# A change to a kernel

A Trainium2 kernel in Tile. Each change is traced through the code before it is run; then its result is given, and at the end why.

## The inputs

From the reference program:

~~~python
D_MODEL = 1024
BATCH = 1
SEQ = 256
DEPTH = 2
CONV_WIDTH = D_MODEL
CONV_TAPS = 3
RWKV_HEAD_DIM = 64
RWKV_WIDTH = D_MODEL
RWKV_HEADS = RWKV_WIDTH // RWKV_HEAD_DIM
RWKV_DECAY_LORA = max(32, int(round(1.8 * D_MODEL ** 0.5 / 32)) * 32)
RWKV_AAA_LORA = max(32, int(round(1.8 * D_MODEL ** 0.5 / 32)) * 32)
RWKV_MV_LORA = max(32, int(round(1.3 * D_MODEL ** 0.5 / 32)) * 32)
RWKV_GATE_LORA = max(32, int(round(0.6 * D_MODEL ** 0.8 / 32)) * 32)
RWKV_GN_EPS = 1e-5 * RWKV_HEAD_DIM
RWKV_COLS = 3 * RWKV_WIDTH + RWKV_DECAY_LORA + RWKV_AAA_LORA + RWKV_GATE_LORA
DILATED_GROUPS = ((128, 1), (512, 4), (2048, 16))
N_DIL_GROUPS = len(DILATED_GROUPS)
ATTN_HEADS_PER_GROUP = 8
ATTN_HEAD_DIM = 64
ATTN_WIDTH = N_DIL_GROUPS * ATTN_HEADS_PER_GROUP * ATTN_HEAD_DIM
ATTN_OUT_WIDTH = ATTN_HEADS_PER_GROUP * ATTN_HEAD_DIM
ATTN_BLOCK = 128
ROT_DIM = ATTN_HEAD_DIM // 4
ROPE_THETA = 500000.0
N_EXPERTS = 16
N_EXPERT_GROUPS = 4
TOP_K = 2
LN_EPS = 1e-5
~~~

The reference program's inputs, by name, type and shape:

~~~text
x: float32 [1, 256, 1024]
positions: int32 [1, 256]
ln_in_g: float32 [1024]
ln_in_b: float32 [1024]
w_in: float32 [2, 1024, 14112]
conv_w: float32 [2, 3, 1024]
rwkv_mu: float32 [2, 3360]
rwkv_w0: float32 [2, 1024]
rwkv_w2: float32 [2, 64, 1024]
rwkv_a0: float32 [2, 1024]
rwkv_a2: float32 [2, 64, 1024]
rwkv_g2: float32 [2, 160, 1024]
rwkv_v0: float32 [1, 1024]
rwkv_v1: float32 [1, 1024, 32]
rwkv_v2: float32 [1, 32, 1024]
rwkv_k_k: float32 [2, 1024]
rwkv_k_a: float32 [2, 1024]
rwkv_r_k: float32 [2, 16, 64]
rwkv_lnx_g: float32 [2, 1024]
rwkv_lnx_b: float32 [2, 1024]
p_a: float32 [2, 1024, 1024]
p_b: float32 [2, 1024, 1024]
p_c: float32 [2, 512, 1024]
w_o: float32 [2, 1024, 1024]
ln1_g: float32 [2, 1024]
ln1_b: float32 [2, 1024]
w_router: float32 [1024, 16]
router_bias: float32 [16]
w_gate: float32 [2, 16, 1024, 512]
w_up: float32 [2, 16, 1024, 512]
w_down: float32 [2, 16, 512, 1024]
ln2_g: float32 [2, 1024]
ln2_b: float32 [2, 1024]
~~~

## The kernel

This version passes the check below. Parts that the changes do not touch are left out, as marked.

~~~python
import math
import numpy as np
import concourse.bass as bass
import concourse.tile as tile
from concourse import mybir
F32 = mybir.dt.float32
F32R = mybir.dt.float32r
I32 = mybir.dt.int32
AF = mybir.ActivationFunctionType
ALU = mybir.AluOpType
AX = mybir.AxisListType
PSUM = bass.MemoryType.PSUM
D = 1024
S = 256
DEPTH = 2
KC = D // 128
NE = 16
CAP = 64
ALPHA = (2 * DEPTH) ** 0.25
LN_EPS = 1e-5
GN_EPS = 1e-5 * 64
C_DECAY = math.exp(-0.5)
GROUPS = ((128, 1), (512, 4), (2048, 16))
NEG = -1e30
FAR = 10000.0
O_GATE, O_CONV, O_RWKV, O_ATTN = 0, 3072, 6144, 9504
def _cm(v):
    return np.ascontiguousarray(v.reshape(-1, 128).T)
def _constants():
# ... lines 30 to 44 left out
    t = np.arange(64)
    out["blk"] = (p[:, None] // 64 == p[None] // 64).astype(np.float64)
    out["tri"] = (p[:, None] < p[None]).astype(np.float64)
    out["ones"] = np.ones((128, 128))
    out["alpha"] = ALPHA * np.eye(128)
    am = []
    for window, d in GROUPS:
        i = (128 + p)[:, None]
        j = np.arange(256)[None]
        ok = (j <= i) & ((i - j) % d == 0) & (i - j <= window)
        am.append(np.where(ok, 0.0, NEG))
    out["amask"] = np.concatenate(am, axis=1)
    out["place"] = np.broadcast_to(t[None] - FAR, (128, 64))
    inv = np.float32(500000.0) ** (-np.arange(0, 16, 2, dtype=np.float32) / np.float32(16))
    out["invf"] = np.broadcast_to(inv.astype(np.float64), (128, 8))
    out["before"] = np.broadcast_to(np.where(np.tril(np.ones((4, 4)), -1), -1e-37, 0.0).reshape(1, 16), (128, 16))
    mixer = ("scanm", "zmask", "lev", "eye32", "blk", "amask")
    off, cols = {}, ([], [])
    for k, v in out.items():
        i = int(k in mixer)
        off[k] = (i, sum(c.shape[1] for c in cols[i]), v.shape[1])
        cols[i].append(v.astype(np.float32))
    return off, [np.ascontiguousarray(np.concatenate(c, axis=1)) for c in cols]
_PCOLS = [("mu_r", 8), ("mu_k", 8), ("mu_v", 8), ("mu_l", 3), ("k_a", 8), ("w0", 8), ("a0", 8), ("v0", 8), ("k_k", 8),
          ("r_k", 8), ("lnx_g", 8), ("lnx_b", 8), ("conv", 24), ("lx_g", 8), ("lx_b", 8), ("l1_g", 8), ("l1_b", 8)]
_POFF = {}
# ... lines 71 to 74 left out
NPC = _n
NDV = _POFF["k_k"]
NPAR = 2 * NPC + KC * NE + NE
STAGES = [(name, j) for stages in ("wave 0", "conv 0123", "wave 1", "attn 0", "wave 2", "attn 1", "wave 3", "p_a 0123", "p_c 0123")
# ... lines 79 to 81 left out
    def wave(j):
        return [("w_in", O_RWKV + i * 1024 + 256 * j, 0) for i in range(3)]
    def attn(hh):
        return [("w_in", O_ATTN + i * 1536 + g * 512 + hh * 256, 1) for g in range(3) for i in range(3)]
    def under(name, j):
        i = 0 if name == "p_a" else 2
        return [("w_in", O_GATE + i * 1024 + 256 * j, 0), (name, 256 * j, 1 if name == "p_c" else 0)]
# ... lines 89 to 100 left out
def _layout(inp):
# ... lines 102 to 126 left out
    def tiles(w, c, rows):
        k = w.shape[0] // 128
        t = w[:, c:c + 256].reshape(k, 128, 256).transpose(1, 0, 2)
        if rows:
            return [t[:, o:o + 4].reshape(128, 1024) for o in range(0, k, 4)]
        return [t[:, :, o:o + 128].reshape(128, 1024) for o in (0, 128)]
    wm, wl = [], []
    for l in range(DEPTH):
        w = f["w_in"][l]
        src = {n: f[n][l] for n in ("w_in", "p_a", "p_b", "p_c", "w_o")}
        wm.append(np.stack([t for n, c, rows in _order() for t in tiles(src[n], c, rows)]))
        lora = np.concatenate([w[:, O_RWKV + 3072:O_RWKV + 3360], f["rwkv_v1"][max(l - 1, 0)]], axis=1)
        wl.append(np.concatenate([lora[:, a:b].reshape(KC, 128, b - a).transpose(1, 0, 2).reshape(128, KC * (b - a))
                                  for a, b in ((0, 128), (128, 208), (208, 320))], axis=1))
    arr["wm"] = np.stack(wm)
    arr["wl"] = np.stack(wl)
    lo = np.zeros((DEPTH, 4, 128, 4, 256), np.float32)
    for l in range(DEPTH):
        for j in range(4):
            c = slice(256 * j, 256 * j + 256)
            lo[l, j, :64, 0] = f["rwkv_w2"][l][:, c]
            lo[l, j, 64:, 0] = f["rwkv_a2"][l][:, c]
# ... lines 149 to 153 left out
    for n in ("w_gate", "w_up"):
        w = f[n].reshape(DEPTH, NE, 4, 2, 128, 512).transpose(0, 1, 2, 4, 3, 5)
        we.append(w.reshape(DEPTH, NE, 4, 128, 1024))
    w = f["w_down"].reshape(DEPTH, NE, 2, 2, 128, 2, 512).transpose(0, 1, 5, 2, 4, 3, 6)
    we.append(w.reshape(DEPTH, NE, 4, 128, 1024))
    arr["we"] = np.concatenate(we, axis=2)
    arr["norms"] = np.stack([f["ln_in_g"], f["ln_in_b"]] + [f[n][l] for l in range(DEPTH)
# ... lines 161 to 163 left out
    return {k: np.ascontiguousarray(v) for k, v in arr.items()}
N4, N2, NG, NP, NZ, NSM, NSS, AHEAD, AHEAD_E, SPLIT, NM, NT = 30, 18, 10, 2, 1, 16, 2, 5, 34, 2, 14, 17
LAG = (1, 3)
class Net:
    def __init__(self, tc, ap, out, dbg=None):
        self.tc, self.nc, self.ap, self.out, self.dbg = tc, tc.nc, ap, out, dbg
        self.n = 0
    def _t(self, tag, bufs, shape, dt, name, pool=None):
        self.n += 1
        return (pool or self.sb).tile(list(shape), dt, tag=tag, bufs=bufs, name=f"{name}_{self.n}")
    def pair(self, shape, name, dt=F32):
        return [self.t4(shape, name, dt) for _ in range(2)]
    def t4(self, shape, name, dt=F32):
        return self._t("t4", N4, shape, dt, name)
    def t2(self, shape, name, dt=F32):
        return self._t("t2", N2, shape, dt, name, self.wk)
    def tg(self, shape, name, dt=F32):
        return self._t("tg", NG, shape, dt, name)
    def tp(self, shape, name):
        return self._t("tp", NP, shape, F32, name, self.wk)
    def tz(self, shape, name):
        return self._t("tz", NZ, shape, F32, name, self.wk)
    def sm(self, shape, name, dt=F32):
        return self._t("sm", NSM, shape, dt, name)
    def bank(self, name):
        self.n += 1
        return self.ps.tile([128, 512], F32, tag="b", bufs=8, name=f"{name}_{self.n}")
    def show(self, name, ap):
        if self.dbg is not None and name in self.dbg:
            for i in range(2):
                self.nc.sync.dma_start(self.dbg[name][:, i, :], ap[i])
    def c(self, name):
        i, o, w = self.coff[name]
        if i:
            return self.cstm[:, o:o + w]
        return self.cst[:, o - 128:o - 128 + w] if o else self.ident
    def pcol(self, t, l, name, j=0, w=1):
        o = l * (NDV if t is self.dv else NPC) + _POFF[name] + j
        return t[:, o:o + w]
    def rsqrt(self, v, name, tag="sm"):
        nc = self.nc
        n = v.shape[1]
        y = self._t(tag, 4 if tag == "nr" else NSM, [128, n], F32, name + "y")
        t = self.sm([128, n], name + "t")
        nc.vector.tensor_scalar(y.bitcast(I32), v.bitcast(I32), -0.5, 1597463007.0, op0=ALU.mult, op1=ALU.add)
        for _ in range(3):
            nc.vector.tensor_tensor(t, y, y, op=ALU.mult)
            nc.vector.scalar_tensor_tensor(t, t, -0.5, v, op0=ALU.mult, op1=ALU.mult)
            nc.vector.scalar_tensor_tensor(y, t, 1.5, y, op0=ALU.add, op1=ALU.mult)
        return y
    def norm_params(self, i):
        g = self.t4([128, D], "ng")
        b = self.t4([128, D], "nb")
        n = self.ap["norms"]
        self.nc.sync.dma_start(g, n[2 * i:2 * i + 1, :].to_broadcast([128, D]))
        self.nc.sync.dma_start(b, n[2 * i + 1:2 * i + 2, :].to_broadcast([128, D]))
        return g, b
    def norm_scale(self, st):
        nc = self.nc
        mv = self.sm([128, 2, 2], "mv")
        for i in range(2):
            nc.vector.bn_aggr(mv[:, i, :], st[:, i, :, :])
        v = self.sm([128, 2], "v")
        nc.vector.tensor_scalar(v, mv[:, :, 1], LN_EPS, None, op0=ALU.add)
        r = self.rsqrt(v, "ln", "nr")
        nm = self._t("nr", 4, [128, 2], F32, "nm")
        nc.vector.scalar_tensor_tensor(nm, mv[:, :, 0], -1.0, r, op0=ALU.mult, op1=ALU.mult)
        return r, nm
    def to_cm(self, src):
        for pr in range(KC // 2):
            ps = self.bank("tr")
            for cc in range(2):
                for i in range(2):
                    self.nc.tensor.transpose(ps[:, cc * 256 + i * 128:cc * 256 + i * 128 + 128],
                                             src[i][:, (2 * pr + cc) * 128:(2 * pr + cc) * 128 + 128], self.c("ident"))
            yield pr, ps.rearrange("p (c t) -> p c t", c=2)
    def hilo(self, hi, lo, src, eng=None):
        self.nc.scalar.copy(hi, src)
        (eng or self.nc.vector).tensor_tensor(lo, src, hi.bitcast(F32), op=ALU.subtract)
    def load(self, i):
        s, _, parts = self.plan[i]
        if self.mo is not None and not parts and len(self.inmo) < NM and (self.ahead < AHEAD_E or len(self.inmo) * NT <= self.int4 * NM):
            t = self._t("mo", NM, [128, s.shape[1]], F32, "mo", self.mo)
            self.inmo.add(i)
        else:
            t = self.t4([128, s.shape[1]], "raw")
            self.int4 += 1
        self.nc.sync.dma_start(t, s)
        self.loaded[i] = t
    def load_ahead(self, i, n):
        for j in range(i, min(n + self.ahead, len(self.plan))):
            if j not in self.loaded and (j < n + AHEAD or not self.plan[j][2]):
                self.load(j)
# ... lines 257 to 271 left out
    def next_raw(self):
        self.asked += 1
        return self.raw(self.asked - 1)
    def open_pool(self, name):
        p = self.tc.tile_pool(name=name, bufs=1)
        return p, p.__enter__()
    def split_ahead(self, eng=None):
        i = self.asked
        while i < len(self.plan) and not self.plan[i][2]:
            i += 1
        while len(self.pre) <= SPLIT and i + len(self.pre) < len(self.plan) and self.plan[i + len(self.pre)][2]:
            w = self.raw(i + len(self.pre))
            hi = self.t4(w.shape, "wh", F32R)
            lo = self.t4(w.shape, "wl", F32R)
            self.hilo(hi, lo, w, eng)
            self.pre.append((hi, lo))
    def next_parts(self):
        self.split_ahead()
        self.asked += 1
        return self.pre.pop(0)
    def mm3(self, out, lh, ll, rh, rl, first, last):
        nc = self.nc
        nc.tensor.matmul(out, lh, rh, start=first, stop=False)
        nc.tensor.matmul(out, lh, rl, start=False, stop=False)
        nc.tensor.matmul(out, ll, rh, start=False, stop=last)
    def dense_w(self, x, tiles=((0, 128), (0, 128))):
        xh, xl = x
# ... lines 299 to 312 left out
    def dense_t(self, x):
        xh, xl = x
        ps = [self.bank("dt") for _ in range(2)]
        for hf in range(2):
            wh, wl = self.next_parts()
            for i in range(2):
                t = slice(128 * i, 128 * i + 128)
                for kk in range(4):
                    self.mm3(ps[i][:, 0:256], xh[hf][:, kk, t], xl[hf][:, kk, t], wh[:, kk, :], wl[:, kk, :],
                             hf + kk == 0, hf + kk == 4)
                self.pump()
        return ps
    def pump(self):
        for g in list(self.chains):
            try:
                next(g)
            except StopIteration:
                self.chains.remove(g)
    def drain_attention(self):
        while any(g.__name__ == "attention" for g in self.chains):
            self.pump()
    def drain(self):
        while self.chains:
            self.pump()
    def shift(self, ps, l, mu, j, dst, m=128, nch=2):
        nc = self.nc
        for c in range(nch):
            z = ps[:m, c * 256:c * 256 + 256]
            d = dst[:m, c, :]
            nc.scalar.activation(d, z, AF.Identity, scale=self.pcol(self.dv, l, mu, j + c)[:m])
            nc.vector.scalar_tensor_tensor(d[:, 1:], z[:, 0:255], self.pcol(self.par, l, mu, j + c)[:m], d[:, 1:],
                                           op0=ALU.mult, op1=ALU.add)
    def sig(self, t):
        self.nc.vector.tensor_scalar(t, t, 0.5, 0.5, op0=ALU.mult, op1=ALU.add)
    def wave(self, l, w, r, k, v, lo, lA, lG, lV, vf, yb):
# ... lines 348 to 351 left out
        for j in range(2):
            nc.tensor.matmul(ps[:, j * 256:j * 256 + 256], lo[0:64, 0, j * 128:j * 128 + 128], lA[0:64, :], start=True, stop=True)
        pa = self.bank("pa")
        for j in range(2):
            nc.tensor.matmul(pa[:, j * 256:j * 256 + 256], lo[64:128, 0, j * 128:j * 128 + 128], lA[64:128, :], start=True, stop=True)
        yield
        sg = self.t2([128, 2, 256], "sg")
# ... lines 359 to 368 left out
        P = self.tp([128, 8, 65], "P")
        nc.gpsimd.memset(P[:, :, 0:1], 1.0)
        nc.scalar.activation(P[:, :, 1:65], cum, AF.Exp, scale=-C_DECAY)
        nc.scalar.activation(cum, cum, AF.Exp, scale=C_DECAY)
        iP = cum
        self.sig(av)
        yield
        if l:
            pv = self.bank("pv")
            for j in range(2):
                nc.tensor.matmul(pv[:, j * 256:j * 256 + 256], lo[0:32, 3, j * 128:j * 128 + 128], lV, start=True, stop=True)
            sv = self.t2([128, 2, 256], "sv")
            for j in range(2):
                nc.scalar.activation(sv[:, j, :], pv[:, j * 256:j * 256 + 256], AF.Tanh, bias=self.pcol(self.dv, l, "v0", j0 + j), scale=0.5)
            self.sig(sv)
            dv = self.t2([128, 2, 256], "dv")
            nc.sync.dma_start(dv, vf[:, j0:j0 + 2, :])
            nc.vector.tensor_tensor(dv, dv, v, op=ALU.subtract)
            nc.vector.tensor_tensor(dv, dv, sv, op=ALU.mult)
            nc.vector.tensor_tensor(v, v, dv, op=ALU.add)
            yield
        sq = self.t2([128, 2, 256], "sq")
        kk = self.t2([128, 2, 256], "kk")
        for j in range(2):
            nc.vector.tensor_scalar(kk[:, j, :], k[:, j, :], self.pcol(par, l, "k_k", j0 + j), None, op0=ALU.mult)
        nc.scalar.activation(sq, kk, AF.Square)
        f = self.t2([128, 2, 256], "f")
        for j in range(2):
            nc.vector.tensor_scalar(f[:, j, :], av[:, j, :], self.pcol(par, l, "k_a", j0 + j), self.pcol(self.dv, l, "k_a", j0 + j),
                                    op0=ALU.mult, op1=ALU.add)
        nc.vector.tensor_tensor(k, k, f, op=ALU.mult)
        yield
        ar = self.t4([128, 2, 4, 128], "ar")
        bk = self.t4([128, 2, 4, 128], "bk")
        arv = ar.rearrange("p j (c2 par) (sl t) -> p (j c2) (par sl) t", par=2, sl=2)
        bkv = bk.rearrange("p j (c2 par) (sl t) -> p (j c2) (par sl) t", par=2, sl=2)
        Pv = P.rearrange("p (jc par) t -> p jc par t", par=2)
        iPv = iP.rearrange("p (jc par) t -> p jc par t", par=2)
        def ch(t):
            return t.rearrange("p j (c2 par t) -> p (j c2) par t", par=2, t=64)
        nc.vector.tensor_tensor(bkv[:, :, 0:4:3, :], ch(k), iPv, op=ALU.mult)
        nc.vector.scalar_tensor_tensor(arv[:, :, 1:3, :], ch(kk), -1.0, Pv[:, :, :, 0:64], op0=ALU.mult, op1=ALU.mult)
        nc.vector.tensor_tensor(kk, kk, av, op=ALU.mult)
        nc.vector.tensor_tensor(bkv[:, :, 1:3, :], ch(kk), iPv, op=ALU.mult)
        yield
        nc.vector.tensor_tensor(arv[:, :, 0:4:3, :], ch(r), Pv[:, :, :, 1:65], op=ALU.mult)
        PC = self.sm([128, 2, 4], "PC")
        nc.vector.tensor_copy(PC.rearrange("p j c -> p (j c)"), P[:, :, 64])
        nb = self.bank("nb")
        for j in range(2):
            for c in range(4):
                c2, p = divmod(c, 2)
                o = (j * 2 + c2) * 2
                nc.tensor.matmul(nb[64 - 64 * p:128 - 64 * p, o:o + 2], sq[:, j, 64 * c:64 * c + 64], self.c("blk")[:, 0:128:64], start=True, stop=True)
        n2 = self.sm([128, 2, 2, 2], "n2")
        nc.vector.tensor_scalar(n2, nb[:, 0:8].rearrange("p (j c q) -> p q j c", j=2, c=2), 1e-24, None, op0=ALU.max)
        nc.vector.reciprocal(n2, n2)
        tv = self.bank("tv")
        for c2 in range(2):
            for j in range(2):
                nc.tensor.transpose(tv[:, (c2 * 2 + j) * 128:(c2 * 2 + j) * 128 + 128], v[:, j, c2 * 128:c2 * 128 + 128], self.c("ident"))
        yield
        UV = [self.t2([128, 2, 2, 2, 64], f"UV{p}") for p in range(2)]
        for p in range(2):
            h = slice(64 * p, 64 * p + 64)
            nc.scalar.copy(UV[p][h].rearrange("p a b c d -> p (a b c d)"), tv[h, :])
        for j in range(2):
            nc.vector.scalar_tensor_tensor(f[:, j, :], r[:, j, :], self.pcol(par, l, "r_k", j0 + j), k[:, j, :],
                                           op0=ALU.mult, op1=ALU.mult)
        rk = f
        for _ in range(LAG[0]):
            yield
        Z = self.tz([128, 2, 2, 4, 128], "Z")
        zm = self.c("zmask").unsqueeze(1).to_broadcast([128, 2, 256])
        for q in range(2):
            hq = slice(64 * q, 64 * q + 64)
            for j in range(2):
                zb = self.bank("zb")
                for c in range(4):
                    nc.tensor.matmul(zb[:, c * 128:c * 128 + 128], bk[hq, j, c, :], ar[hq, j, c, :], start=True, stop=True)
                nc.vector.tensor_tensor(Z[:, q, j, :, :].rearrange("p (c2 par) t -> p c2 (par t)", par=2),
                                        zb.rearrange("p (c2 t) -> p c2 t", c2=2), zm, op=ALU.mult)
                yield
        XE = self.t2([128, 2, 8, 32], "XE")
        X, E = XE[:, 0], XE[:, 1]
        Zx = Z.rearrange("p q j (c2 par) t -> p (q j c2) (par t)", par=2)
        def strict(u, a, b):
            o = (1 - u) * 128 + u * 64
            return Zx[64 * u + a:64 * u + a + 32, :, o + b:o + b + 32]
        TF = self.t2([128, 8, 64], "TF")
        nv = n2.rearrange("p q j c -> p (q j c)")
        def scaled(d, u, a, b):
            h = slice(64 * u + a, 64 * u + a + 32)
            nc.vector.tensor_tensor(d[h], strict(u, a, b), nv[h].unsqueeze(2).to_broadcast([32, 8, 32]), op=ALU.mult)
        for u in range(2):
            for a in (0, 32):
                scaled(X, u, a, a)
        yield
        bkT = self.t4([128, 2, 4, 128], "bkT")
        for j in range(2):
            tb = self.bank("tb")
            for c in range(4):
                nc.tensor.transpose(tb[:, c * 128:c * 128 + 128], bk[:, j, c, :], self.c("ident"))
            nc.scalar.copy(bkT[:, j, :, :].rearrange("p c t -> p (c t)"), tb)
        AV = []
        for p in range(2):
            h = slice(64 * p, 64 * p + 64)
            pb = self.bank("pb")
            for q in range(2):
                for j in range(2):
                    for c2 in range(2):
                        o = ((q * 2 + j) * 2 + c2) * 64
                        nc.tensor.matmul(pb[:, o:o + 64], Z[h, q, j, 2 * c2 + p, :], UV[p][h, c2, j, q, :], start=True, stop=True)
            t = self.t2([128, 2, 2, 2, 64], f"AV{p}")
            nc.scalar.copy(t.rearrange("p a b c d -> p (a b c d)"), pb)
            AV.append(t)
        yield
        TT = self.t2([128, 2, 8, 32], "TT")
        T, Tt = TT[:, 0], TT[:, 1]
        WW = self.t2([128, 2, 8, 32], "W")
        lev = self.c("lev")
        def bc(a):
            return a.unsqueeze(1).to_broadcast([128, 8, 32])
        def flat(a):
            return a.rearrange("p i t -> p (i t)")
        def prod(lhs, rhs, name):
            b = self.bank(name)
            for i in range(8):
                for h in range(4):
                    hs = slice(32 * h, 32 * h + 32)
                    nc.tensor.matmul(b[hs, i * 32:i * 32 + 32], lhs[hs, i, :], rhs[hs, i, :], start=True, stop=True, tile_position=(32 * h, 32 * h))
            return b[:, 0:256].rearrange("p (i t) -> p i t", t=32)
        for u in range(2):
            nc.gpsimd.memset(TF[64 * u + 32:64 * u + 64, :, 0:32], 0.0)
            scaled(TF[:, :, 32:64], u, 0, 32)
        nc.vector.tensor_tensor(Tt, X, bc(lev[:, 0:32]), op=ALU.mult)
        nc.vector.tensor_tensor(Tt, Tt, bc(self.c("eye32")), op=ALU.add)
        nc.vector.transpose(flat(T), flat(Tt))
        yield
        for lv in range(1, 5):
            W = WW[:, lv % 2]
            nc.vector.tensor_tensor(E, X, bc(lev[:, 32 * lv:32 * lv + 32]), op=ALU.mult)
            b = prod(E, T, "mw")
            yield
            nc.scalar.copy(W, b)
            yield
            b = prod(Tt, W, "m")
            yield
            nc.vector.tensor_tensor(T, T, b, op=ALU.add)
            if lv < 4:
                nc.vector.transpose(flat(Tt), flat(T))
            yield
        nc.vector.transpose(flat(Tt), flat(T))
        b = self.bank("mw")
        bv = b[:, 0:256].rearrange("p (i t) -> p i t", t=32)
        for i in range(8):
            for u in range(2):
                h, g = slice(64 * u, 64 * u + 32), slice(64 * u + 32, 64 * u + 64)
                nc.tensor.matmul(bv[g, i, :], TF[h, i, 32:64], T[h, i, :], start=True, stop=True, tile_position=(64 * u, 64 * u + 32))
        yield
        W = WW[:, 1]
        for u in range(2):
            h, g = slice(64 * u, 64 * u + 32), slice(64 * u + 32, 64 * u + 64)
            nc.scalar.copy(W[g], bv[g])
            nc.vector.tensor_copy(TF[h, :, 0:32], Tt[h])
            nc.vector.tensor_copy(TF[g, :, 32:64], Tt[g])
        yield
        b = self.bank("mt")
        bv = b[:, 0:256].rearrange("p (i t) -> p i t", t=32)
        for i in range(8):
            for u in range(2):
                h, g = slice(64 * u, 64 * u + 32), slice(64 * u + 32, 64 * u + 64)
                nc.tensor.matmul(bv[h, i, :], W[g, i, :], Tt[g, i, :], start=True, stop=True, tile_position=(64 * u + 32, 64 * u))
        yield
        for u in range(2):
            h = slice(64 * u, 64 * u + 32)
            nc.vector.tensor_copy(TF[h, :, 32:64], bv[h])
        yield
        Ttv = TF.rearrange("p (q j c2) t -> p q j c2 t", q=2, j=2)
        y = self.t2([128, 2, 2, 2, 64], "y")
        St = None
        for c in range(4):
            c2, p = divmod(c, 2)
            u = 1 - p
            us, vs = slice(64 * u, 64 * u + 64), slice(64 * p, 64 * p + 64)
            GY = AV[p][:, :, :, c2, :]
            if c:
                for q in range(2):
                    hq = slice(64 * q, 64 * q + 64)
                    gb = self.bank("gb")
                    for j in range(2):
                        nc.tensor.matmul(gb[:, j * 64:j * 64 + 64], ar[hq, j, c, :], St[hq, j, :], start=True, stop=True)
                    nc.vector.tensor_tensor(GY[:, q, :, :], gb[:, 0:128].rearrange("p (j t) -> p j t", j=2), GY[:, q, :, :], op=ALU.add)
                yield
            ub = self.bank("ub")
            for j in range(2):
                for q in range(2):
                    o = (j * 2 + q) * 64
                    nc.tensor.matmul(ub[us, o:o + 64], Ttv[us, q, j, c2, :], GY[us, q, j, :], start=True, stop=True)
            nc.vector.tensor_tensor(UV[p][us, c2], ub[us, 0:256].rearrange("p (j q t) -> p j q t", j=2, q=2),
                                    n2[us, :, :, c2].rearrange("p q j -> p j q").unsqueeze(3).to_broadcast([64, 2, 2, 64]), op=ALU.mult)
            yield
            if c < 3:
                sb = self.bank("sb")
                for j in range(2):
                    for q in range(2):
                        nc.tensor.matmul(sb[64 * q:64 * q + 64, j * 64:j * 64 + 64], bkT[:, j, c, 64 * q:64 * q + 64],
                                         UV[p][:, c2, j, q, :], start=True, stop=True)
            yb_ = self.bank("yb")
            for q in range(2):
                for j in range(2):
                    o = (q * 2 + j) * 64
                    nc.tensor.matmul(yb_[vs, o:o + 64], Z[us, q, j, c, 64 * p:64 * p + 64], UV[p][us, c2, j, q, :], start=True, stop=True)
            if c < 3:
                sbv = sb[:, 0:128].rearrange("p (j t) -> p j t", j=2)
                dec = PC[:, :, c].unsqueeze(2).to_broadcast([128, 2, 64])
                Sn = self._t("ss", NSS, [128, 2, 64], F32, "S", self.wk)
                if St is None:
                    nc.vector.tensor_tensor(Sn, sbv, dec, op=ALU.mult)
                else:
                    nc.vector.tensor_tensor(Sn, sbv, St, op=ALU.add)
                    nc.vector.tensor_tensor(Sn, Sn, dec, op=ALU.mult)
                St = Sn
            nc.vector.tensor_tensor(y[vs, c2].rearrange("p j q t -> p q j t"), yb_[vs, 0:256].rearrange("p (q j t) -> p q j t", q=2, j=2),
                                    GY[vs], op=ALU.add)
            yield
        y8 = y.rearrange("p a b c t -> p (a b c) t")
        sm = self.sm([128, 8], "gs")
        nc.vector.tensor_reduce(sm, y8, axis=AX.X, op=ALU.add)
        nc.vector.tensor_scalar(sm, sm, -1.0 / 64, None, op0=ALU.mult)
        nc.vector.tensor_tensor(y8, y8, sm.unsqueeze(2).to_broadcast([128, 8, 64]), op=ALU.add)
        y2 = self.t2([128, 8, 64], "y2")
        nc.scalar.activation(y2, y8, AF.Square)
        yield
        va = self.sm([128, 8], "va")
        nc.vector.tensor_reduce(va, y2, axis=AX.X, op=ALU.add)
        nc.vector.tensor_scalar(va, va, 1.0 / 64, GN_EPS, op0=ALU.mult, op1=ALU.add)
        rs = self.rsqrt(va, "gn")
        nc.vector.tensor_tensor(y8, y8, rs.unsqueeze(2).to_broadcast([128, 8, 64]), op=ALU.mult)
        for _ in range(LAG[1]):
            yield
        bb = self.bank("bb")
        nc.tensor.matmul(bb, self.c("blk"), rk.rearrange("p j t -> p (j t)"), start=True, stop=True)
        yt = self.bank("yt")
        for j in range(2):
            for c2 in range(2):
                nc.tensor.transpose(yt[:, j * 256 + c2 * 128:j * 256 + c2 * 128 + 128], y[:, c2, j, :, :].rearrange("p q t -> p (q t)"),
                                    self.c("ident"))
        gb = self.bank("gg")
        for j in range(2):
            for i in range(2):
                nc.tensor.matmul(gb[:, j * 256:j * 256 + 256], lo[0:80, 1 + i, j * 128:j * 128 + 128], lG[:, i, :], start=(i == 0), stop=(i == 1))
        yield
        yc = self.t2([128, 2, 256], "yc")
        for j in range(2):
            nc.scalar.activation(yc[:, j, :], yt[:, j * 256:j * 256 + 256], AF.Identity,
                                 bias=self.pcol(par, l, "lnx_b", j0 + j), scale=self.pcol(par, l, "lnx_g", j0 + j))
        bo = y2.rearrange("p a t -> p (a t)").rearrange("p (j t) -> p j t", j=2)
        nc.vector.tensor_tensor(bo, bb.rearrange("p (j t) -> p j t", j=2), v, op=ALU.mult)
        yield
        nc.vector.tensor_tensor(yc, yc, bo, op=ALU.add)
        nc.vector.tensor_tensor(yb[w // 2][:, j0 % 4:j0 % 4 + 2, :], gb.rearrange("p (j t) -> p j t", j=2), yc, op=ALU.mult)
        yield
    def router_tables(self):
        nc = self.nc
        self.gw, self.gsum = [], []
        for l in range(DEPTH):
            gw = self.const.tile([128, KC, NE], F32, name=f"gw{l}")
            bw = self.tg([128, KC, NE], "bw")
            for t, n in ((gw, "l1_g"), (bw, "l1_b")):
                nc.vector.scalar_tensor_tensor(t, self.rw.rearrange("p (k e) -> p k e", e=NE), -1.0,
                                               self.pcol(self.par, l, n, 0, 8).unsqueeze(2).to_broadcast([128, KC, NE]),
                                               op0=ALU.mult, op1=ALU.mult)
            ks = self.sm([128, 2, NE], "ks")
            for i, t in enumerate((gw, bw)):
                nc.vector.tensor_reduce(ks[:, i, :], t.rearrange("p k e -> p e k"), axis=AX.X, op=ALU.add)
            b = self.bank("gs")
            nc.tensor.matmul(b[:, 0:2 * NE], self.c("ones"), ks.rearrange("p i e -> p (i e)"), start=True, stop=True)
            gsum = self.const.tile([128, 2, NE], F32, name=f"gsum{l}")
            nc.vector.tensor_copy(gsum, b[:, 0:2 * NE].rearrange("p (i e) -> p i e", i=2))
            self.gw.append(gw)
            self.gsum.append(gsum)
    def rope_tables(self):
        nc = self.nc
        pf = self.sm([128, 2], "pf")
        nc.vector.tensor_copy(pf, self.pos)
        a = self.sm([128, 2, 8], "ang")
        nc.vector.tensor_tensor(a, self.c("invf").unsqueeze(1).to_broadcast([128, 2, 8]), pf.unsqueeze(2).to_broadcast([128, 2, 8]), op=ALU.mult)
        m = self.sm([128, 2, 8], "m")
        nc.vector.tensor_scalar(m, a, 1.0 / (2 * math.pi), 12582912.0, op0=ALU.mult, op1=ALU.add)
        nc.vector.tensor_scalar(m, m, -12582912.0, None, op0=ALU.add)
        c1 = 6.28125
        c2 = float(np.float32(np.round((2 * math.pi - c1) * 2 ** 20) / 2 ** 20))
        c3 = float(np.float32(2 * math.pi - c1 - c2))
        for cc in (c1, c2, c3):
            nc.vector.scalar_tensor_tensor(a, m, -cc, a, op0=ALU.mult, op1=ALU.add)
        nc.vector.tensor_scalar(a, a, 3.1415925, -3.1415925, op0=ALU.min, op1=ALU.max)
        self.sin = self.const.tile([128, 2, 8], F32, name="sin")
        self.nsin = self.const.tile([128, 2, 8], F32, name="nsin")
        self.cos = self.const.tile([128, 2, 16], F32, name="cos")
# ... lines 669 to 674 left out
    def attention(self, hh, g, q, k, v, st, yc):
        nc = self.nc
        T = []
        for t, name in ((q, "qT"), (k, "kT")):
            tv = t.rearrange("p i (h e) -> p i h e", e=64)
            tmp = self.t2([128, 2, 4, 16], "rt")
            nc.vector.tensor_tensor(tmp[:, :, :, 0:8], tv[:, :, :, 8:16], self.nsin.unsqueeze(2).to_broadcast([128, 2, 4, 8]), op=ALU.mult)
            nc.vector.tensor_tensor(tmp[:, :, :, 8:16], tv[:, :, :, 0:8], self.sin.unsqueeze(2).to_broadcast([128, 2, 4, 8]), op=ALU.mult)
            nc.vector.tensor_tensor(tv[:, :, :, 0:16], tv[:, :, :, 0:16], self.cos.unsqueeze(2).to_broadcast([128, 2, 4, 16]), op=ALU.mult)
            nc.vector.tensor_tensor(tv[:, :, :, 0:16], tv[:, :, :, 0:16], tmp, op=ALU.add)
            yield
# ... lines 686 to 689 left out
            x = self.t2([128, 2, 256], name)
            nc.scalar.copy(x.rearrange("p a b -> p (a b)"), b)
            T.append(x)
            yield
        qT, kT = T
# ... lines 695 to 698 left out
        for qb in range(2):
            nk = 128 * (qb + 1)
            s = (s0, s1)[qb]
            for e in range(2):
                he = slice(64 * e, 64 * e + 64)
                b = self.bank("sc")
                for hp in range(2):
                    nc.tensor.matmul(b[:, hp * nk:hp * nk + nk], qT[he, hp, qb * 128:qb * 128 + 128], kT[he, hp, 0:nk], start=True, stop=True)
                o = g * 256 + 128 - qb * 128
                nc.vector.tensor_tensor(s[:, e, :, :], b[:, 0:2 * nk].rearrange("p (h t) -> p h t", h=2),
                                        am[:, o:o + nk].unsqueeze(1).to_broadcast([128, 2, nk]), op=ALU.add)
            yield
            nc.vector.tensor_reduce(mx[:, qb].rearrange("p hp e -> p e hp"), s, axis=AX.X, op=ALU.max)
# ... lines 712 to 723 left out
        for qb in range(2):
            s = (s0, s1)[qb]
            for kb in range(qb + 1):
# ... lines 727 to 734 left out
                else:
                    nc.scalar.copy(t.rearrange("p a b -> p (a b)"), b)
                pts.append(t)
                yield
        o = self.bank("o")
# ... lines 740 to 746 left out
        def bc(a):
            return a.unsqueeze(2).to_broadcast([128, 8, 64])
        if g == 0:
            acc = self.t2([128, 8, 64], "acc")
            nc.vector.tensor_copy(acc, ov)
            st.append((acc, den, nm))
        else:
            acc, den0, nm0 = st[-1]
# ... lines 755 to 769 left out
            nc.vector.tensor_tensor(acc, acc, tmp, op=ALU.add)
            st.append((acc, dn, nmn))
        yield
        if g == 2:
# ... lines 774 to 788 left out
    def mixer(self, l, h, vf):
        nc = self.nc
        self.ahead = AHEAD
        wk, self.wk = self.open_pool(f"wk{l}")
        self.cstm = self._t("tm", 1, self.ap["cstm"].shape, F32, "cstm", self.wk)
        src, (r, nm) = h
        h = self.pair([128, D], "h")
        for hf in range(2):
            o = slice(512 * hf, 512 * hf + 512)
            nc.scalar.activation(h[0][:, o], src[0][hf], AF.Identity, bias=nm[:, 0:1], scale=r[:, 0:1])
            nc.vector.tensor_scalar(h[1][:, o], src[1][hf], r[:, 1:2], nm[:, 1:2], op0=ALU.mult, op1=ALU.add)
        self.split_ahead(nc.gpsimd)
        x = (self.pair([128, 4, S], "xh", F32R), self.pair([128, 4, S], "xl", F32R))
        for pr, ps in self.to_cm(h):
            o = slice(2 * pr % 4, 2 * pr % 4 + 2)
            t = self.t2([128, 2, 256], "xc")
            for c in range(2):
# ... lines 806 to 822 left out
        if l:
            lV = self.t2([32, 256], "lV")
            nc.scalar.copy(lV, ps[0:32, 256:512])
        lA = lA[:, 0, :]
        nc.sync.dma_start(self.cstm, self.ap["cstm"])
# ... lines 828 to 836 left out
        def wave(w):
# ... lines 838 to 840 left out
            for i, mu in enumerate(("mu_r", "mu_k", "mu_v")):
# ... lines 842 to 844 left out
                if i == 2 and l == 0:
                    nc.sync.dma_start(vf[:, 2 * w:2 * w + 2, :], d)
                rkv.append(d)
            if self.serial:
                self.drain()
            self.chains.append(self.wave(l, w, *rkv, lo, lA, lG, lV, vf, yb))
        def attn(hh, yc):
            st = []
            for g in range(3):
                qkv = []
                for i in range(3):
                    ps = self.dense_t(x)
                    t = self.t2([128, 2, 256], "qkv"[i])
                    for ii in range(2):
                        nc.scalar.copy(t[:, ii, :], ps[ii][:, 0:256])
                    qkv.append(t)
                if self.serial:
                    self.drain()
                self.chains.append(self.attention(hh, g, *qkv, st, yc))
        def two(ps):
            return ps.rearrange("p (c t) -> p c t", c=2)
        def gate():
            ps = self.dense_w(x)
            t = self.tg([128, 2, 256], "gate")
            nc.scalar.activation(t, two(ps), AF.Tanh, scale=0.5)
            return t
        def under(t, ps, m):
            nc.vector.scalar_tensor_tensor(t, t, 1.0, two(ps), op0=ALU.add, op1=ALU.mult)
            if m is not None:
                nc.vector.tensor_tensor(t, m, t, op=ALU.add)
            return t
# ... lines 876 to 878 left out
        def conv(j):
            ps = self.dense_w(x)
            tc_ = self.t2([128, 2, 256], "tc")
            nc.scalar.copy(tc_, two(ps))
            ps = self.dense_w(x)
            t = self.tp([128, 2, 258], "tcv")
            nc.gpsimd.memset(t[:, :, 0:2], 0.0)
            nc.vector.tensor_tensor(t[:, :, 2:258], two(ps), tc_, op=ALU.mult)
            a = self.t2([128, 2, 256], "cv")
# ... lines 888 to 894 left out
            nc.vector.tensor_tensor(a, two(ps), a, op=ALU.mult)
            o = slice(2 * j % 4, 2 * j % 4 + 2)
            self.hilo(ya[0][j // 2][:, o, :], ya[1][j // 2][:, o, :], a)
        for what, j in STAGES:
# ... lines 899 to 906 left out
            else:
# ... lines 908 to 910 left out
                m[j] = under(t, self.dense_w(ya) if what == "p_a" else self.dense_w(yc, ((0, 128), (128, 128))), m[j])
        gb = [gate() for _ in range(4)]
        self.drain()
        ybs = (self.pair([128, 4, S], "ybh", F32R), self.pair([128, 4, S], "ybl", F32R))
        for i in range(2):
            self.hilo(ybs[0][i], ybs[1][i], yb[i])
        wk.__exit__(None, None, None)
        mo, self.mo = self.open_pool(f"mo{l}")
        self.mo_pool = mo
        mm = (self.pair([128, 4, S], "mh", F32R), self.pair([128, 4, S], "ml", F32R))
        for j in range(4):
            o = slice(2 * j % 4, 2 * j % 4 + 2)
            mh, ml = mm[0][j // 2][:, o, :], mm[1][j // 2][:, o, :]
            t = under(gb[j], self.dense_w(ybs), m[j])
            nc.scalar.activation(mh, t, AF.Copy, scale=0.5)
            nc.vector.scalar_tensor_tensor(ml, t, 0.5, mh.bitcast(F32), op0=ALU.mult, op1=ALU.subtract)
# ... lines 927 to 932 left out
        def block(j, ps):
            o = slice(256 * j, 256 * j + 256)
            for i in range(2):
                nc.vector.tensor_tensor(h[i][:, o], h[i][:, o], ps[i][:, 0:256], op=ALU.add)
# ... lines 937 to 943 left out
            hc = self.tg([128, 2, 256], "hc")
            nc.scalar.copy(hc.rearrange("p a b -> p (a b)"), b)
            yield
            for cc in range(2):
# ... lines 948 to 950 left out
        for j in range(4):
            self.chains.append(block(j, self.dense_t(mm)))
        self.drain()
        r, nm = self.norm_scale(st)
# ... lines 955 to 959 left out
    def moe(self, l, u, r, nm, lg):
        nc = self.nc
        self.ahead = AHEAD_E
        gb = [[self.tg([128, 512], "n") for _ in range(2)] for _ in range(2)]
        for hf in range(2):
            for j in range(2):
                n = 2 * (1 + 2 * l) + j
                nc.sync.dma_start(gb[hf][j], self.ap["norms"][n:n + 1, 512 * hf:512 * hf + 512].to_broadcast([128, 512]))
        us = (self.pair([128, D], "uh", F32R), self.pair([128, D], "ul", F32R))
        nc.scalar.activation(u[0], u[0], AF.Identity, bias=nm[:, 0:1], scale=r[:, 0:1])
        nc.gpsimd.tensor_scalar(u[1], u[1], r[:, 1:2], nm[:, 1:2], op0=ALU.mult, op1=ALU.add)
        self.load_ahead(self.asked, self.asked)
        def s16(n):
            return self.sm([128, 2, NE], n)
        def s2(n):
            return self.sm([128, 2], n)
        def b16(a):
            return a.unsqueeze(2).to_broadcast([128, 2, NE])
        V = nc.vector
        mx = s2("mx")
        V.tensor_reduce(mx, lg, axis=AX.X, op=ALU.min)
        sm = s2("sm")
# ... lines 982 to 984 left out
        for i in range(2):
            nc.scalar.copy(us[0][i], u[i])
        sel = s16("sel")
        for i in range(2):
            V.scalar_tensor_tensor(sel[:, i, :], self.rbias, sm[:, i:i + 1], ex[:, i, :], op0=ALU.mult, op1=ALU.add)
        def before(a, n, name):
            d = self._t("sq", 2, [128, n, 4, 4], F32, name)
            V.tensor_tensor(d, a.unsqueeze(2).to_broadcast([128, n, 4, 4]), a.unsqueeze(3).to_broadcast([128, n, 4, 4]), op=ALU.subtract)
            d16 = d.rearrange("p n a b -> p n (a b)")
            V.tensor_tensor(d16, d16, self.c("before").unsqueeze(1).to_broadcast([128, n, 16]), op=ALU.is_gt)
            c = self.sm([128, n, 4], name)
            V.tensor_reduce(c, d, axis=AX.X, op=ALU.add)
            return c
# ... lines 998 to 1002 left out
        V.tensor_reduce(gs.rearrange("p i g -> p (i g)"), t, axis=AX.X, op=ALU.add)
        cg = before(gs, 2, "cg").rearrange("p i g -> p (i g)").unsqueeze(2).to_broadcast([128, 8, 4])
        mask = s16("mask")
        mv = mask.rearrange("p i (g e) -> p (i g) e", e=4)
# ... lines 1007 to 1009 left out
        m32 = mask.rearrange("p i e -> p (i e)")
        nc.tensor.matmul(rb[:, 0:2 * NE], self.c("tri"), m32, start=True, stop=False)
        nc.tensor.matmul(rb[:, NE:2 * NE], self.c("ones"), mask[:, 0, :], start=False, stop=True)
        rr = s16("rr")
        V.scalar_tensor_tensor(rr, mask, -FAR, rb[:, 0:2 * NE].rearrange("p (i e) -> p i e", i=2), op0=ALU.mult, op1=ALU.add)
        io = self.c("place").unsqueeze(1).to_broadcast([128, 4, 64])
        def places(g):
            o = self.tg([128, 2, 4, 64], "O", F32R)
            e = slice(4 * g, 4 * g + 4)
            for i in range(2):
                V.tensor_tensor(o[:, i], io, rr[:, i, e].unsqueeze(2).to_broadcast([128, 4, 64]), op=ALU.is_equal)
            return o
        nxt = places(0)
        for i in range(2):
            nc.gpsimd.tensor_tensor(us[1][i], u[i], us[0][i].bitcast(F32), op=ALU.subtract)
        comb = s16("comb")
        V.tensor_tensor(comb, ex, mask, op=ALU.mult)
        V.tensor_reduce(sm, comb, axis=AX.X, op=ALU.add)
        V.reciprocal(sm, sm)
        V.tensor_scalar(sm, sm, 0.5, None, op0=ALU.mult)
        V.tensor_tensor(comb, comb, b16(sm), op=ALU.mult)
# ... lines 1031 to 1048 left out
        for p in range(NE // 2):
            if p % 2 == 0:
                O = nxt
# ... lines 1052 to 1128 left out
        def stats():
            for i in range(2):
                for hf in range(2):
                    V.bn_stats(st[:, i, hf, :], acc[i][hf])
# ... lines 1133 to 1139 left out
        return acc, self.norm_scale(st)
    def rest(self, l, u, over, us, uc, bufs, half):
        nc = self.nc
        us = [[t.bitcast(F32) for t in part] for part in us]
# ... lines 1144 to 1154 left out
            def part(w, k):
                t = bufs[self.turn]
                self.turn = 1 - self.turn
                nc.sync.dma_start(t, self.ap["we"][l, bass.ds(e, 1), w].rearrange("a p n -> p (a n)"))
                return t.rearrange("p (k n) -> p k n", k=k)
# ... lines 1160 to 1184 left out
    def build(self, serial=False, layers=DEPTH):
# ... lines 1186 to 1188 left out
        with tc.tile_pool(name="const", bufs=1) as self.const, tc.tile_pool(name="sb", bufs=1) as self.sb, \
                tc.tile_pool(name="ps", bufs=1, space=PSUM) as self.ps:
# ... lines 1191 to 1194 left out
            self.ident = self.const.tile([128, 128], F32, name="ident")
            nc.sync.dma_start(self.ident, ap["cst"][:, 0:128])
            self.par = self.const.tile([128, NPAR], F32, name="par")
            nc.sync.dma_start(self.par, ap["par"])
            self.pos = self.const.tile([128, 2], I32, name="pos")
            nc.sync.dma_start(self.pos, ap["pos"])
            self.cst = self.const.tile([128, cst[0].shape[1] - 128], F32, name="cst")
# ... lines 1202 to 1218 left out
            self.dv = self.const.tile([128, DEPTH * NDV], F32, name="dv")
# ... lines 1220 to 1232 left out
            self.hsave = nc.dram_tensor("hsave", (DEPTH, 2, 128, D), F32).ap()
            self.ovd = nc.dram_tensor("ovd", (NE, 128, 2), F32).ap()
            vf = nc.dram_tensor("vfirst", (128, KC, S), F32).ap()
# ... lines 1236 to 1249 left out
_IN = ["x", "pos", "cst", "cstm", "par", "wm", "wl", "lo", "we", "norms"]
def kernel(**inputs):
    import concourse.bacc as bacc
    from concourse.bass_utils import run_bass_kernel_spmd
    arr = _layout(inputs)
    nc = bacc.Bacc("TRN2", target_bir_lowering=False, num_devices=1)
    aps = {n: nc.dram_tensor(f"in_{n}", arr[n].shape, mybir.dt.from_np(arr[n].dtype), kind="ExternalInput").ap() for n in _IN}
    out = nc.dram_tensor("out_h", (S, D), F32, kind="ExternalOutput").ap()
    with tile.TileContext(nc) as tc:
        Net(tc, aps, out).build()
    r = run_bass_kernel_spmd(nc, [{f"in_{n}": arr[n] for n in _IN}], core_ids=[0])
    return r.results[0]["out_h"].reshape(1, S, D)
~~~

## The check

Each version is built for the chip and then run in the instruction-level simulator with its race detector on. The run must end, and the outputs must be finite and agree with the reference within bounds. A version can fail by a data race, a semaphore race, a deadlock, NaN or inf, wrong values, a read of memory that it has not written, or a refusal by the build. The simulator fills memory that was never written with NaN and refuses most reads of bytes that still belong to an earlier tile. Tile gives a tile its slot at its first write; tiles of one tag take their slots in the order in which the code first writes them, while other ready work may be reordered; a deadlock over slots is found when the kernel is built. The race detector takes semaphore waits and drains, with what follows from them, as order. Queue order serves between TensorE's matmuls and transposes, except in the row-tile case below; on another engine it does not order a compute instruction's write after an earlier compute instruction's read, whatever the distance. It also counts as data races, when nothing orders them, two engines on one PSUM bank and 32-partition quadrant, reads included; two matmuls from different row tiles of one tiling mode into one bank and quadrant; and two Pool instructions in which different Q7 cores both read or both write the same 16 partitions, the cores being counted from each operand's start partition. A wait on an engine's compute instruction covers its earlier compute instructions. Most reads of SBUF or PSUM bytes last written under another tensor's name are refused, padding included.

## Change 1, to the kernel above

~~~diff
--- before.py
+++ after.py
@@ -412,8 +412,9 @@
         nc.vector.tensor_tensor(bkv[:, :, 1:3, :], ch(kk), iPv, op=ALU.mult)
         yield
         nc.vector.tensor_tensor(arv[:, :, 0:4:3, :], ch(r), Pv[:, :, :, 1:65], op=ALU.mult)
-        PC = self.sm([128, 2, 4], "PC")
-        nc.vector.tensor_copy(PC.rearrange("p j c -> p (j c)"), P[:, :, 64])
+        PC = self.sm([128, 2, 4, 2], "PC")
+        nc.vector.tensor_tensor(PC.rearrange("p j c q -> p (j c) q"), P[:, :, 64:65].to_broadcast([128, 8, 2]),
+                                self.c("blk")[:, 0:128:64].unsqueeze(1).to_broadcast([128, 8, 2]), op=ALU.mult)
         nb = self.bank("nb")
         for j in range(2):
             for c in range(4):
@@ -432,6 +433,7 @@
         for p in range(2):
             h = slice(64 * p, 64 * p + 64)
             nc.scalar.copy(UV[p][h].rearrange("p a b c d -> p (a b c d)"), tv[h, :])
+            nc.gpsimd.memset(UV[p][64 - 64 * p:128 - 64 * p], 0.0)
         for j in range(2):
             nc.vector.scalar_tensor_tensor(f[:, j, :], r[:, j, :], self.pcol(par, l, "r_k", j0 + j), k[:, j, :],
                                            op0=ALU.mult, op1=ALU.mult)
@@ -470,18 +472,6 @@
             for c in range(4):
                 nc.tensor.transpose(tb[:, c * 128:c * 128 + 128], bk[:, j, c, :], self.c("ident"))
             nc.scalar.copy(bkT[:, j, :, :].rearrange("p c t -> p (c t)"), tb)
-        AV = []
-        for p in range(2):
-            h = slice(64 * p, 64 * p + 64)
-            pb = self.bank("pb")
-            for q in range(2):
-                for j in range(2):
-                    for c2 in range(2):
-                        o = ((q * 2 + j) * 2 + c2) * 64
-                        nc.tensor.matmul(pb[:, o:o + 64], Z[h, q, j, 2 * c2 + p, :], UV[p][h, c2, j, q, :], start=True, stop=True)
-            t = self.t2([128, 2, 2, 2, 64], f"AV{p}")
-            nc.scalar.copy(t.rearrange("p a b c d -> p (a b c d)"), pb)
-            AV.append(t)
         yield
         TT = self.t2([128, 2, 8, 32], "TT")
         T, Tt = TT[:, 0], TT[:, 1]
@@ -551,20 +541,21 @@
             c2, p = divmod(c, 2)
             u = 1 - p
             us, vs = slice(64 * u, 64 * u + 64), slice(64 * p, 64 * p + 64)
-            GY = AV[p][:, :, :, c2, :]
-            if c:
+            gb = self.bank("gb")
+            for j in range(2):
                 for q in range(2):
-                    hq = slice(64 * q, 64 * q + 64)
-                    gb = self.bank("gb")
-                    for j in range(2):
-                        nc.tensor.matmul(gb[:, j * 64:j * 64 + 64], ar[hq, j, c, :], St[hq, j, :], start=True, stop=True)
-                    nc.vector.tensor_tensor(GY[:, q, :, :], gb[:, 0:128].rearrange("p (j t) -> p j t", j=2), GY[:, q, :, :], op=ALU.add)
-                yield
+                    o = slice((j * 2 + q) * 64, (j * 2 + q) * 64 + 64)
+                    nc.tensor.matmul(gb[us, o], Z[:, q, j, c, us], UV[p][:, c2, j, q, :], start=True, stop=(c == 0))
+                    if c:
+                        nc.tensor.matmul(gb[us, o], ar[:, j, c, us], St[:, j, q, :], start=False, stop=True)
+            G = self.t2([128, 2, 2, 64], "G")
+            nc.vector.tensor_copy(G[us].rearrange("p j q t -> p (j q t)"), gb[us, 0:256])
+            yield
             ub = self.bank("ub")
             for j in range(2):
                 for q in range(2):
                     o = (j * 2 + q) * 64
-                    nc.tensor.matmul(ub[us, o:o + 64], Ttv[us, q, j, c2, :], GY[us, q, j, :], start=True, stop=True)
+                    nc.tensor.matmul(ub[us, o:o + 64], Ttv[us, q, j, c2, :], G[us, j, q, :], start=True, stop=True)
             nc.vector.tensor_tensor(UV[p][us, c2], ub[us, 0:256].rearrange("p (j q t) -> p j q t", j=2, q=2),
                                     n2[us, :, :, c2].rearrange("p q j -> p j q").unsqueeze(3).to_broadcast([64, 2, 2, 64]), op=ALU.mult)
             yield
@@ -575,22 +566,23 @@
                         nc.tensor.matmul(sb[64 * q:64 * q + 64, j * 64:j * 64 + 64], bkT[:, j, c, 64 * q:64 * q + 64],
                                          UV[p][:, c2, j, q, :], start=True, stop=True)
             yb_ = self.bank("yb")
-            for q in range(2):
-                for j in range(2):
-                    o = (q * 2 + j) * 64
-                    nc.tensor.matmul(yb_[vs, o:o + 64], Z[us, q, j, c, 64 * p:64 * p + 64], UV[p][us, c2, j, q, :], start=True, stop=True)
+            for j in range(2):
+                for q in range(2):
+                    o = slice((j * 2 + q) * 64, (j * 2 + q) * 64 + 64)
+                    if c:
+                        nc.tensor.matmul(yb_[vs, o], ar[:, j, c, vs], St[:, j, q, :], start=True, stop=False)
+                    nc.tensor.matmul(yb_[vs, o], Z[:, q, j, c, vs], UV[p][:, c2, j, q, :], start=(c == 0), stop=True)
             if c < 3:
-                sbv = sb[:, 0:128].rearrange("p (j t) -> p j t", j=2)
-                dec = PC[:, :, c].unsqueeze(2).to_broadcast([128, 2, 64])
-                Sn = self._t("ss", NSS, [128, 2, 64], F32, "S", self.wk)
+                sbv = sb[:, 0:128].rearrange("p (j t) -> p j t", j=2).unsqueeze(2).to_broadcast([128, 2, 2, 64])
+                dec = PC[:, :, c].unsqueeze(3).to_broadcast([128, 2, 2, 64])
+                Sn = self._t("ss", NSS, [128, 2, 2, 64], F32, "S", self.wk)
                 if St is None:
                     nc.vector.tensor_tensor(Sn, sbv, dec, op=ALU.mult)
                 else:
                     nc.vector.tensor_tensor(Sn, sbv, St, op=ALU.add)
                     nc.vector.tensor_tensor(Sn, Sn, dec, op=ALU.mult)
                 St = Sn
-            nc.vector.tensor_tensor(y[vs, c2].rearrange("p j q t -> p q j t"), yb_[vs, 0:256].rearrange("p (q j t) -> p q j t", q=2, j=2),
-                                    GY[vs], op=ALU.add)
+            nc.scalar.copy(y[vs, c2].rearrange("p j q t -> p (j q t)"), yb_[vs, 0:256])
             yield
         y8 = y.rearrange("p a b c t -> p (a b c) t")
         sm = self.sm([128, 8], "gs")
~~~

### Trace

1. The diff, hunk by hunk.
- Hunk 1: `PC` (tag `sm`) grows to [128, 2, 4, 2], holding `P[:, :, 64]` times columns 0 and 64 of `blk`.
- Hunk 2: a GpSimd memset zeroes partitions `64-64p:128-64p` of `UV[p]` (tag `t2`).
- Hunk 3: the `AV` block goes: two `pb` banks, two `t2` tiles, two ScalarE copies.
- Hunk 4: one `gb` bank per chunk, 128-row matmuls into `gb[us]`, a new `t2` tile `G`; `ub` reads `G`.
- Hunk 5: `yb_[vs]` accumulates `ar·St` and `Z·UV`; `Sn` (tag `ss`) becomes [128, 2, 2, 64]; `y` is filled by a ScalarE copy.

2. `PC`. `blk` is `p[:, None] // 64 == p[None] // 64`, so column 0 is 1 on partitions 0-63 and column 64 is 1 on 64-127. `P` is [128, 8, 65], dim 1 being (j c). So `PC[part, j, c, q]` is the decay of chunk c where part // 64 == q, and 0 elsewhere. `blk` lies in `cstm`, already read by the `nb` matmuls. Both inputs are SBUF from partition 0, shape [128, 8, 2], and the broadcasts are step-0 free dims. Size 64 bytes, below `rt`-like growth of any concern: the `gn` rsqrt tiles are 32 bytes, `s16` tiles 128 bytes under the same tag.

3. State. Does the mask keep the heads apart? `sb[64q:64q+64, j*64:...]` holds head q on partitions 64q onward. `sbv` broadcasts it over q: [128, 2, 2, 64]. `dec = PC[:, :, c]` is [128, 2, 2], broadcast to the same shape.
- c=0: `Sn[part, j, q] = sb[part, j] * dec`, zero where part // 64 != q.
- c=1, 2: `sbv + St` puts the other head's finite values off the block, then `* dec` zeroes them; on the block it is the old formula.
All 128 partitions of `sb[:, 0:128]` are written by four matmuls. Hence `ar[:, j, c, us]` against `St[:, j, q, :]` over 128 rows equals the old `ar[hq, ...]` against `St[hq, j, :]`. One PSUM input, three free dims, fp32: legal.

4. The memset. p=0 covers partitions 64-127, p=1 covers 0-63; the ScalarE copy covers `h`, the other half. Is that the half `us`? With u = 1-p, `us = 64(1-p):64(1-p)+64`, the same range. So `UV[p]` is wholly written under its own name before the first 128-row read.

5. Two Pool memsets back to back. The check counts two Pool instructions where different Q7 cores write the same 16 partitions, cores counted from the start partition. The Trainium skill, "GPSIMD Engine Reference", warns that consecutive Pool instructions do not order the cores. Here `UV0[64:128]` and `UV1[0:64]` are different tiles and disjoint partitions. The other Pool writes in `wave` go to `P[:, :, 0:1]` and to `TF`. On slot reuse in `t2`, the first write of a tile waits for the earlier tile's release, which depends on all its accessors. No shared bytes remain unordered.

6. G values. Old: `GY[us] = Z[vs, q, j, c, us]ᵀ · UV[p][vs] + ar·St`. New: `Z[:, q, j, c, us]ᵀ · UV[p][:, c2, j, q, :]`, adding rows `us`. Are those rows still zero when read?
- c=0: p=0, c2=0, `UV0[64:128, 0]` zero; written afterwards by the `ub` product.
- c=1: p=1, c2=0, `UV1[0:64, 0]` zero.
- c=2: `UV0[64:128, 1]`, untouched by c=0, which wrote c2=0.
- c=3: `UV1[0:64, 1]`, likewise.
The write `UV[p][us, c2]` depends on `ub`, which depends on `G`, which depends on `gb`, so the read comes first by data flow. `Z` is fully written by the four masked products and finite, so the extra term is exactly 0.

7. Accumulation in `gb`. The Trainium skill, "PSUM — Partial Sum Buffer", states that a first matmul clears the written bits of the whole bank on its quadrants, not the data. At c=1 the order is columns 0-63 start, 0-63 add, then 64-127 start, 64-127 add, and so to 255. Each group closes before the next start, so no open sum loses its bits. At c=0 each group is one matmul with start and stop. Other chains take their own tiles from `bank`. `G[us]` copies `gb[us, 0:256]`, all written, layout (j q t), matching `G[us, j, q, :]`.

8. y values. Old: `Z[us, ..., vs]ᵀ·U + Z[vs, ..., vs]ᵀ·V + ar[.., vs]·St`. New: the 128-row `Z[:, q, j, c, vs]` against `UV[p]`, now holding U on `us` and V on `vs`, plus `ar[:, j, c, vs]·St`. Is `St` still the previous state? `St = Sn` is executed after the `yb_` loop, so yes. With `NSS` = 2, S0 and S1 take both slots; S2 at c=2 reuses the slot of S0, whose last readers are at c=1. At c=3 `yb_` reads S2. The flags are start on `ar·St` for c>0, start on `Z·UV` for c=0, groups again consecutive. Column order (j q) matches `y[vs, c2]` as (j q t), contiguous for fixed c2.

9. Row tiles and banks. All `gb` and `yb_` matmuls span 128 rows from partition 0 with 64 output partitions at 0 or 64: one row tile per bank, the same form as `sb`. `gb` has one reader, VectorE; `yb_` has one reader, ScalarE, each after TensorE by a read-after-write wait. `ub` operands both start at `us`.

10. Removed waits and neighbours. The `AV` copies ordered only `AV` readers, all gone. The new ScalarE writes of `y` are followed by VectorE `tensor_reduce(sm, y8)`, a tracked cross-engine dependency; the four chunks cover both halves and both c2.

11. Slots. `AV0` and `AV1` lived to the end of the scan; each `G` lives from its copy to the `ub` matmuls. Peak `t2` holding in a wave falls by one, though allocations rise by two. Banks per wave fall: two `pb` and six `gb` become four `gb`. Each `gb` is drained before its `yield`. One extra `yield` at c=0 shifts the interleave by one pump; `dense_w`, `raw` and parts of `wave` and `attention` are left out, so that effect is not traceable.

12. Space. `Sn` goes from 128×4 = 512 to 256×4 = 1024 bytes; two slots add 1024 bytes per partition in pool `wk`. `G` is 1 KiB within a 2 KiB tag. The total cannot be formed, since the constant widths and allocations in `build` are left out.

13. Weighing. No printed line shows a fault certain on any schedule. Possible ones, in order met: a refusal for 1 KiB more SBUF, then a slot cycle from the shifted interleave; neither follows from the printed code. The riskiest new access is the 128-row read of `UV[p][:, c2, j, q, :]` in `gb`, closed by `nc.gpsimd.memset(UV[p][64 - 64 * p:128 - 64 * p], 0.0)`. The version is expected to pass.

Verdict before the run: it passes the check (chance of passing: 77 in 100).

### Result

The version passed the check.

## Why change 1 passed

A near version failed with a data race:

~~~text
PsumBankConflict: PSUM bank conflict (core 0): PE WRITE(gb_212_1630) and the earlier PE WRITE(gb_212_1630) both use PSUM bank 5, partitions 0-31, and nothing orders them: the earlier instruction is PE instruction #1035 and engine PE is only synchronized with PE instructions through #1018. PSUM collision: two Tensor Engine matmuls from different row tiles (stationary operands at SBUF partitions 64 and 0, tiling mode 64x64) write the same PSUM bank quadrant (partitions 0-63 and 0-63) without ordering. The PE array runs different row tiles of one tiling mode concurrently; on trn2 this is NRT error 1004 (PSUM_COLLISION) at 4 or more fp32 columns per matmul and silently wrong sums at 1-2 columns. [cut]
~~~

From that version to this one:

~~~diff
--- before.py
+++ after.py
@@ -413,6 +413,7 @@
         yield
         nc.vector.tensor_tensor(arv[:, :, 0:4:3, :], ch(r), Pv[:, :, :, 1:65], op=ALU.mult)
-        PC = self.sm([128, 2, 4], "PC")
-        nc.vector.tensor_copy(PC.rearrange("p j c -> p (j c)"), P[:, :, 64])
+        PC = self.sm([128, 2, 4, 2], "PC")
+        nc.vector.tensor_tensor(PC.rearrange("p j c q -> p (j c) q"), P[:, :, 64:65].to_broadcast([128, 8, 2]),
+                                self.c("blk")[:, 0:128:64].unsqueeze(1).to_broadcast([128, 8, 2]), op=ALU.mult)
         nb = self.bank("nb")
         for j in range(2):
@@ -433,4 +434,5 @@
             h = slice(64 * p, 64 * p + 64)
             nc.scalar.copy(UV[p][h].rearrange("p a b c d -> p (a b c d)"), tv[h, :])
+            nc.gpsimd.memset(UV[p][64 - 64 * p:128 - 64 * p], 0.0)
         for j in range(2):
             nc.vector.scalar_tensor_tensor(f[:, j, :], r[:, j, :], self.pcol(par, l, "r_k", j0 + j), k[:, j, :],
@@ -544,7 +546,7 @@
                 for q in range(2):
                     o = slice((j * 2 + q) * 64, (j * 2 + q) * 64 + 64)
-                    nc.tensor.matmul(gb[us, o], Z[vs, q, j, c, us], UV[p][vs, c2, j, q, :], start=True, stop=(c == 0))
+                    nc.tensor.matmul(gb[us, o], Z[:, q, j, c, us], UV[p][:, c2, j, q, :], start=True, stop=(c == 0))
                     if c:
-                        nc.tensor.matmul(gb[us, o], ar[64 * q:64 * q + 64, j, c, us], St[64 * q:64 * q + 64, j, :], start=False, stop=True)
+                        nc.tensor.matmul(gb[us, o], ar[:, j, c, us], St[:, j, q, :], start=False, stop=True)
             G = self.t2([128, 2, 2, 64], "G")
             nc.vector.tensor_copy(G[us].rearrange("p j q t -> p (j q t)"), gb[us, 0:256])
@@ -569,10 +571,10 @@
                     o = slice((j * 2 + q) * 64, (j * 2 + q) * 64 + 64)
                     if c:
-                        nc.tensor.matmul(yb_[vs, o], ar[64 * q:64 * q + 64, j, c, vs], St[64 * q:64 * q + 64, j, :], start=True, stop=False)
+                        nc.tensor.matmul(yb_[vs, o], ar[:, j, c, vs], St[:, j, q, :], start=True, stop=False)
                     nc.tensor.matmul(yb_[vs, o], Z[:, q, j, c, vs], UV[p][:, c2, j, q, :], start=(c == 0), stop=True)
             if c < 3:
-                sbv = sb[:, 0:128].rearrange("p (j t) -> p j t", j=2)
-                dec = PC[:, :, c].unsqueeze(2).to_broadcast([128, 2, 64])
-                Sn = self._t("ss", NSS, [128, 2, 64], F32, "S", self.wk)
+                sbv = sb[:, 0:128].rearrange("p (j t) -> p j t", j=2).unsqueeze(2).to_broadcast([128, 2, 2, 64])
+                dec = PC[:, :, c].unsqueeze(3).to_broadcast([128, 2, 2, 64])
+                Sn = self._t("ss", NSS, [128, 2, 2, 64], F32, "S", self.wk)
                 if St is None:
                     nc.vector.tensor_tensor(Sn, sbv, dec, op=ALU.mult)
~~~

The easiest place to break was the PSUM accumulation in `gb` and `yb_`, where `Z·UV` and `ar·St` now share one bank tile. The rule comes from the message, and the Trainium skill, "PSUM — Partial Sum Buffer", agrees with it: two TensorE writes from different row tiles of one tiling mode into one bank and quadrant collide, and queue order does not separate them.

The near version used 64-row operands for every `gb` matmul, and for `ar` and `St` in `yb_`. At c=1, `us` is 0:64 and `vs` is 64:128, so `Z[vs, q, j, c, us]` starts at partition 64 while `ar[64 * q:64 * q + 64, j, c, us]` with q=0 starts at 0, both writing `gb[us, o]`. This is likely the pair reported: partitions 64 and 0, mode 64x64, output 0-63. The original kernel also had 64-row `ar[hq, j, c, :]` operands but took a separate `gb` bank per q, and its `Z[h, ...]` products went to `pb`.

The passing version contracts over all 128 rows, `Z[:, q, j, c, us]` and `ar[:, j, c, us]`, so each bank sees one row tile. The memset of `UV[p][64 - 64 * p:128 - 64 * p]` and the `blk` mask in `PC` make the extra rows contribute zero. The pass is a simulator result; the chip was not run.

The trace in hindsight. The forecast was right. Step 9 decided it: every `gb` and `yb_` matmul spans 128 rows, one row tile per bank, which is exactly what the near version lacked. Steps 3, 4 and 6 supplied the zeros that keep the values. Step 11 alone is inexact: `AV0` was last read at c=2, not at the end of the scan, and in the `lv` rounds, where no `G` is live yet, the `t2` holding falls by two tiles, not one. Step 13 ranked the `UV[p]` read above the row-tile risk, although the near version failed on the latter. Steps 11 and 12 rested on left-out lines; the result settles both doubts: the added 1024 bytes fit, and the shifted interleave made no slot cycle.

To carry over. When matmuls that used separate PSUM banks are merged into one bank tile, list the start partition and row count of every stationary operand per quadrant written, and confirm a single row tile. If operands are widened to 128 rows for that, check who writes the added rows and that they contribute zero at the time of the read.
